# A change to a kernel

A Trainium2 kernel in Tile. Each change is traced through the code before it is run; then its result is given, and at the end why.

## The inputs

From the reference program:

~~~python
D_MODEL = 2048
BATCH = 1
SEQ = 256
DEPTH = 1
N_ATT_HEADS = 8
HEAD_DIM = 128
ATT_WIDTH = N_ATT_HEADS * HEAD_DIM
MOBA_BLOCK = 256
MOBA_TOPK = 3
Q_CHUNK = 128
N_SGU_GROUPS = 8
SGU_GROUP_DIM = 128
SGU_WIDTH = N_SGU_GROUPS * SGU_GROUP_DIM
SGU_CHUNK = 128
IN_SPLITS = (ATT_WIDTH, ATT_WIDTH, ATT_WIDTH, ATT_WIDTH,
             SGU_WIDTH, SGU_WIDTH, SGU_WIDTH,
             D_MODEL, D_MODEL)
IN_WIDTH = 4 * ATT_WIDTH + 3 * SGU_WIDTH + 2 * D_MODEL
EPS = 1e-6
NEG_INF = -1e30
kernel_name = "hybrid_moba_gmlp_gated_layer"
_drawn_inputs = setup_inputs
def setup_inputs(seed: int = 0) -> dict:
    key = jax.random.key(seed)
    ks = jax.random.split(key, 12)
    f32 = jnp.float32
    x = jax.random.normal(ks[0], (BATCH, SEQ, D_MODEL), f32)
    norm_g = 1.0 + 0.02 * jax.random.normal(ks[1], (DEPTH, D_MODEL), f32)
    w_in = jax.random.normal(ks[2], (DEPTH, D_MODEL, IN_WIDTH), f32) * D_MODEL ** -0.5
    q_norm_g = 1.0 + 0.02 * jax.random.normal(ks[3], (DEPTH, HEAD_DIM), f32)
    k_norm_g = 1.0 + 0.02 * jax.random.normal(ks[4], (DEPTH, HEAD_DIM), f32)
    sgu_norm_g = 1.0 + 0.02 * jax.random.normal(ks[5], (DEPTH, SGU_GROUP_DIM), f32)
    w_spatial = jax.random.normal(ks[6], (DEPTH, N_SGU_GROUPS, SGU_CHUNK, SGU_CHUNK), f32) * SGU_CHUNK ** -0.5
    b_spatial = 1.0 + 0.1 * jax.random.normal(ks[7], (DEPTH, N_SGU_GROUPS, SGU_CHUNK), f32)
    w_proj_a = jax.random.normal(ks[8], (DEPTH, ATT_WIDTH, D_MODEL), f32) * ATT_WIDTH ** -0.5
    w_proj_b = jax.random.normal(ks[9], (DEPTH, SGU_WIDTH, D_MODEL), f32) * SGU_WIDTH ** -0.5
    w_out = jax.random.normal(ks[10], (DEPTH, D_MODEL, D_MODEL), f32) * D_MODEL ** -0.5
    return {"x": x, "norm_g": norm_g, "w_in": w_in, "q_norm_g": q_norm_g,
            "k_norm_g": k_norm_g, "sgu_norm_g": sgu_norm_g, "w_spatial": w_spatial,
            "b_spatial": b_spatial, "w_proj_a": w_proj_a, "w_proj_b": w_proj_b,
            "w_out": w_out}
def setup_inputs(seed=0):
    import zlib
    import numpy as np
    out = dict(_drawn_inputs(seed))
    spreads = {}
    factors = {'norm_g': 6.342, 'q_norm_g': 8.0, 'k_norm_g': 8.0, 'sgu_norm_g': 8.0, 'b_spatial': 2.845}
    for name, (base, spread) in spreads.items():
        noise = np.random.default_rng([zlib.crc32(name.encode()), seed]).standard_normal(out[name].shape)
        drawn = base * np.exp(spread * noise) if base else spread * noise
        out[name] = __import__('jax').numpy.asarray(drawn.astype(out[name].dtype))
    for name, factor in factors.items():
        out[name] = (out[name] * factor).astype(out[name].dtype)
    return out
~~~

## The kernel

This version passes the check below.

~~~python
from contextlib import ExitStack
import numpy as np
import concourse.bacc as bacc
import concourse.bass as bass
import concourse.tile as tile
from concourse import mybir
from concourse.bass_utils import run_bass_kernel_spmd
from concourse.masks import make_identity
from concourse._compat import with_exitstack
F32 = mybir.dt.float32
F32R = mybir.dt.float32r
BF16 = mybir.dt.bfloat16
U8 = mybir.dt.uint8
AF = mybir.ActivationFunctionType
ALU = mybir.AluOpType
AX = mybir.AxisListType
P = 128
S = 256
D = 2048
KT = D // P
H = 8
EPS = 1e-6
NEG_INF = -1e30
ATT_SCALE = P ** -0.5
WORDS = 2048
B = 512
COLS = {"q": 0, "k": 1024, "v": 2048, "za": 3072, "ub": 4096, "vb": 5120, "zb": 6144,
        "ga": 7168, "gb": 9216}
SK = (0, 1, 2, 3)
MIXED = (4, 5, 0, 1, 6, 2, 3, 7)
GATE = (5, 0, 1, 6, 2, 3, 4, 7)
OUT = ((0, 1, 4, 2, 5, 3, 6, 7), (4, 0, 1, 5, 2, 3, 6, 7))
FIRST = (0, 1, 4, 5, 6, 2, 3, 7)
FIRST_SK = (2, 3)
NVEC = KT + 2 + H
def schedule():
    s = []
    def quad(name, c, order):
        s.extend(("quad", name, c, kp, n) for n, kp in enumerate(order))
    quad("q", 0, FIRST)
    for name in ("k", "v", "za", "vb", "ub", "zb"):
        quad(name, 0, MIXED)
    for c in range(4):
        quad("g", c, GATE)
        s.extend(("proj", "proj", c, q, q) for q in range(4))
    for c in range(2):
        quad("out", c, OUT[c])
    return s
@with_exitstack
def hybrid_layer_kernel(
    ctx: ExitStack,
    tc: tile.TileContext,
    w: bass.AP,
    xT: bass.AP,
    x: bass.AP,
    wsT: bass.AP,
    sg: bass.AP,
    out: bass.AP,
):
    nc = tc.nc
    G = schedule()
    NG = len(G)
    const = ctx.enter_context(tc.tile_pool(name="const", bufs=1))
    big = ctx.enter_context(tc.tile_pool(name="big", bufs=10))
    unit = ctx.enter_context(tc.tile_pool(name="unit", bufs=10))
    wpool = ctx.enter_context(tc.tile_pool(name="wpool", bufs=6))
    small = ctx.enter_context(tc.tile_pool(name="small", bufs=4))
    psum = ctx.enter_context(tc.tile_pool(name="psum", bufs=1, space=bass.MemoryType.PSUM))
    def slot(dtype, name):
        return big.tile([P, WORDS], dtype, tag="big", name=name)
    def u(name, dtype=F32):
        return unit.tile([P, B], dtype, tag="u", name=name)
    def bank(b, name):
        return psum.tile([P, B], F32, tag=f"b{b}", name=name)
    def f(ap):
        return ap.bitcast(F32)
    raw, wh, wl, th, tl = {}, {}, {}, {}, {}
    def strassen(i):
        if i >= NG or G[i][0] != "quad":
            return False
        if G[i][1] == G[0][1]:
            return G[i][3] in FIRST_SK
        return G[i][3] in SK or (G[i][1] == "g" and G[i][3] == 4)
    def load_piece(i, a, b):
        nc.sync.dma_start(raw[i][:, a:b], w[i, :, a:b])
    def new_raw(i):
        raw[i] = wpool.tile([P, WORDS], F32, tag="raw", bufs=4, name=f"raw{i}")
    def load(i, pieces=1):
        if i >= NG:
            return
        new_raw(i)
        n = WORDS // pieces
        for a in range(pieces):
            load_piece(i, a * n, (a + 1) * n)
    def halve(h, l, r):
        nc.scalar.copy(h, r)
        nc.vector.tensor_tensor(l, r, f(h), op=ALU.subtract)
    def split(i, pieces=1, js=None):
        if i >= NG:
            return
        r = raw[i]
        if not strassen(i):
            if i not in wh:
                wh[i] = wpool.tile([P, WORDS], F32R, tag="wh", bufs=3, name=f"wh{i}")
                wl[i] = wpool.tile([P, WORDS], F32R, tag="wl", bufs=3, name=f"wl{i}")
            n = WORDS // pieces
            for j in js or range(pieces):
                sl = slice(j * n, (j + 1) * n)
                halve(wh[i][:, sl], wl[i][:, sl], r[:, sl])
            return
        t = wpool.tile([P, WORDS], F32, tag="raw", bufs=4, name=f"t{i}")
        two = t[:, 0:2 * B].rearrange("p (a n) -> p a n", a=2)
        nc.vector.tensor_tensor(two, r[:, B:3 * B].rearrange("p (a n) -> p a n", a=2),
                                r[:, None, 0:B].to_broadcast([P, 2, B]), op=ALU.add)
        nc.vector.tensor_tensor(t[:, 2 * B:3 * B], t[:, 0:B], r[:, 2 * B:3 * B], op=ALU.add)
        nc.vector.tensor_tensor(t[:, 3 * B:], t[:, 2 * B:3 * B], r[:, 3 * B:], op=ALU.add)
        wh[i] = wpool.tile([P, 3 * B], F32R, tag="whp", bufs=2, name=f"whp{i}")
        wl[i] = wpool.tile([P, 3 * B], F32R, tag="wlp", bufs=2, name=f"wlp{i}")
        th[i] = wpool.tile([P, WORDS], F32R, tag="wh", bufs=3, name=f"th{i}")
        tl[i] = wpool.tile([P, WORDS], F32R, tag="wl", bufs=3, name=f"tl{i}")
        a, b = slice(0, 2 * B), slice(2 * B, WORDS)
        nc.scalar.copy(wh[i], r[:, B:])
        for sl in (a, b):
            nc.scalar.copy(th[i][:, sl], t[:, sl])
        nc.vector.tensor_tensor(wl[i], r[:, B:], f(wh[i]), op=ALU.subtract)
        for sl in (a, b):
            nc.vector.tensor_tensor(tl[i][:, sl], t[:, sl], f(th[i][:, sl]), op=ALU.subtract)
    X = {}
    def heads(ap):
        return ap.rearrange("p (h d) -> p h d", d=P)
    xv = const.tile([P, NVEC + S], F32, name="xv")
    vec = xv[:, 0:NVEC]
    xt = [slot(F32, f"xt{i}").rearrange("p (k t) -> p k t", t=S) for i in range(2)]
    xu_h, xu_l = [], []
    def load_x(p0, p1):
        nc.sync.dma_start(xt[p0 // 8][:, p0 % 8:(p1 - 1) % 8 + 1, :],
                          xT[:, NVEC + p0 * S:NVEC + p1 * S].rearrange("p (k t) -> p k t", t=S))
    new_raw(0)
    nc.sync.dma_start(xv, xT[:, 0:NVEC + S])
    load_piece(0, 0, B)
    load_piece(0, B, 2 * B)
    load_x(1, 2)
    load_piece(0, 2 * B, WORDS)
    load_x(2, 4)
    load(1, pieces=2)
    load_x(8, 10)
    load(2, pieces=2)
    load_x(10, 12)
    load(3, pieces=2)
    load_x(12, 14)
    load_x(4, 8)
    load_x(14, 16)
    def load_nat():
        X["xn"] = [slot(F32, f"xnat{m}") for m in range(2)]
        for m in range(2):
            nc.sync.dma_start(X["xn"][m], x[m * P:(m + 1) * P, :])
    for i in range(2):
        xu_h.append(slot(F32R, f"xuh{i}").rearrange("p (k t) -> p k t", t=S))
        xu_l.append(slot(F32R, f"xul{i}").rearrange("p (k t) -> p k t", t=S))
    warm = unit.tile([P, B], BF16, tag="u", name="warm")
    nc.vector.memset(warm, 0.0)
    ps_w = bank(0, "ps_w")
    for _ in range(8):
        nc.tensor.matmul(ps_w, warm[:, 0:P], warm, start=True, stop=True)
    def split_x(kp, js=None):
        i, a = kp // 4, 2 * (kp % 4)
        for j in js or range(2):
            src = xv[:, NVEC:] if kp + j == 0 else xt[i][:, a + j, :]
            nc.scalar.activation(xt[i][:, a + j, :], src, AF.Copy, scale=vec[:, 2 * kp + j:2 * kp + j + 1])
        sl = slice(a + js[0], a + js[0] + 1) if js else slice(a, a + 2)
        src = xt[i][:, sl, :]
        nc.scalar.copy(xu_h[i][:, sl, :], src)
        nc.vector.tensor_tensor(xu_l[i][:, sl, :], src, f(xu_h[i][:, sl, :]), op=ALU.subtract)
    ident = const.tile([P, P], F32, name="ident")
    make_identity(nc, ident)
    mhalf = const.tile([P, 8], F32, name="mhalf")
    nc.gpsimd.memset(mhalf, -0.5)
    tri_f = u("tri_f").rearrange("p (h t) -> p h t", t=P)
    nc.gpsimd.memset(tri_f, 1.0)
    nc.gpsimd.affine_select(out=tri_f, in_=tri_f, pattern=[[0, 4], [-1, P]], base=0,
                            channel_multiplier=1, compare_op=ALU.is_ge, fill=0.0)
    tri = const.tile([P, 4, P], U8, name="tri")
    nc.gpsimd.tensor_copy(tri, tri_f)
    gain = const.tile([P, P], F32, name="gain")
    def load_mix():
        X["ws"] = [u(f"ws{c}") for c in range(2)]
        for c in range(2):
            t = heads(X["ws"][c])
            nc.sync.dma_start(t, wsT[:, 4 * c:4 * c + 4, :])
            nc.gpsimd.affine_select(out=t, in_=t, pattern=[[0, 4], [1, P]], base=0,
                                    channel_multiplier=-1, compare_op=ALU.is_ge, fill=0.0)
        nc.sync.dma_start(gain, bass.AP(tensor=sg.tensor, offset=sg.offset, ap=[[0, P], [1, P]]))
    rstd = const.tile([P, 2], F32, name="rstd")
    ssum = const.tile([P, 2], F32, name="ssum")
    def rsqrt(dst, src, n, count):
        ms = small.tile([P, 8], F32, tag="ms", name="ms")
        nc.vector.tensor_scalar(ms[:, :n], src, 1.0 / count, EPS, op0=ALU.mult, op1=ALU.add)
        nc.gpsimd.tensor_tensor(dst, ms[:, :n], mhalf[:, :n], op=ALU.pow)
    def stats():
        for m in range(2):
            t = X["xn"][m]
            nc.scalar.activation(t, t, AF.Square, accum_out=ssum[:, m:m + 1])
        rsqrt(rstd, ssum, 2, D)
    def spare(t):
        return t.rearrange("p (k h) t -> p k h t", h=2)[:, :, 0, P:]
    def forms_4():
        Fs = u("F4").rearrange("p (a k t) -> p a k t", a=4, t=P)
        four_forms(Fs, xt[1][:, 0:2, :])
        X["F4"] = Fs[:, :, 0]
    def halves_4():
        nc.scalar.copy(spare(xu_h[0]), X["F4"])
        nc.vector.tensor_tensor(spare(xu_l[0]), X["F4"], f(spare(xu_h[0])), op=ALU.subtract)
    def forms(src, name):
        Fs = slot(F32, f"F{name}").rearrange("p (a k t) -> p a k t", a=4, t=P)
        four_forms(Fs, src)
        X["F", name] = Fs
    def four_forms(Fs, src):
        X4 = src.rearrange("p (k h) t -> p k h t", h=2)
        a11, a12, a21, a22 = X4[:, :, 0, 0:P], X4[:, :, 1, 0:P], X4[:, :, 0, P:], X4[:, :, 1, P:]
        F = [Fs[:, a] for a in range(4)]
        nc.vector.tensor_tensor(F[0], a22, a21, op=ALU.subtract)
        nc.vector.scalar_tensor_tensor(F[1], F[0], -1.0, a11, op0=ALU.mult, op1=ALU.subtract)
        nc.vector.tensor_tensor(F[2], a11, a21, op=ALU.subtract)
        nc.vector.tensor_tensor(F[3], a12, F[1], op=ALU.add)
    def halves_f(name):
        Fh = X["Fh", name] = slot(F32R, f"Fh{name}").rearrange("p (a k t) -> p a k t", a=4, t=P)
        Fl = X["Fl", name] = slot(F32R, f"Fl{name}").rearrange("p (a k t) -> p a k t", a=4, t=P)
        nc.scalar.copy(Fh, X["F", name])
        nc.vector.tensor_tensor(Fl, X["F", name], f(Fh), op=ALU.subtract)
    def three(acc, hi, lo, bh, bl, start, stop, first=False):
        order = ((lo, bh), (hi, bh), (hi, bl))
        if first:
            order = ((hi, bh), (lo, bh), (hi, bl))
        for n, (a, b) in enumerate(order):
            nc.tensor.matmul(acc, a, b, start=(start and n == 0), stop=(stop and n == 2))
    BLK = {"12": 0, "11": 1, "22": 2, "21": 3}
    def direct(L, hs, ls, i, kp, start, stop):
        t, a = kp // 4, 2 * (kp % 4)
        order = [(c, kh) for c in range(4) for kh in range(2)]
        if i == 0:
            order = [(c, kh) for kh in range(2) for col in (1, 0) for c in (col, 2 + col)]
        for c, kh in order:
            r, col = c // 2, c % 2
            hi = hs[t][:, a + kh, r * P:(r + 1) * P]
            lo = ls[t][:, a + kh, r * P:(r + 1) * P]
            o = BLK[f"{kh + 1}{col + 1}"] * B
            three(L[c], hi, lo, wh[i][:, o:o + B], wl[i][:, o:o + B], start[c == 3] and kh == 0, stop and kh == 1,
                  first=(i == 0))
    def seven(E, L, i, kp, first, last, started, hs, ls, Fh, Fl):
        a = 2 * (kp % 4)
        def A(kh, r):
            return hs[kp // 4][:, a + kh, r * P:(r + 1) * P], ls[kp // 4][:, a + kh, r * P:(r + 1) * P]
        def Fm(n):
            if kp == 4:
                return spare(hs[0])[:, n], spare(ls[0])[:, n]
            return Fh[:, n, kp, :], Fl[:, n, kp, :]
        def W(b):
            o = (BLK[b] - 1) * B
            return wh[i][:, o:o + B], wl[i][:, o:o + B]
        def T(n):
            return th[i][:, n * B:(n + 1) * B], tl[i][:, n * B:(n + 1) * B]
        for acc, (hi, lo), (bh, bl) in ((L[0], A(1, 0), W("21")), (L[1], Fm(3), W("22")), (E[0], A(0, 0), W("11")),
                                       (E[3], Fm(0), T(0)), (E[2], Fm(2), T(1)), (E[1], Fm(1), T(2)),
                                       (L[2], A(1, 1), T(3))):
            three(acc, hi, lo, bh, bl, first if any(acc is e for e in E) else not started, last and any(acc is e for e in E))
    def early(E, name, res=None):
        c11, h, c22, c12 = (u(f"{name}_{n}") for n in ("c11", "h", "c22", "c12"))
        nc.scalar.copy(c11, E[0])
        nc.vector.tensor_tensor(h, E[1], c11, op=ALU.add)
        nc.vector.tensor_tensor(c12, E[3], h, op=ALU.add)
        nc.vector.tensor_tensor(h, E[2], h, op=ALU.add)
        nc.vector.tensor_tensor(c22, E[3], h, op=ALU.add)
        if res:
            for t, r, op in ((c11, res[0], ALU.add), (c12, res[1], ALU.subtract), (h, res[2], ALU.add),
                             (c22, res[3], ALU.subtract)):
                nc.vector.tensor_tensor(t, t, r, op=op)
        return c11, c12, h, c22
    def final_one(L, e, j, sl=slice(0, B)):
        nc.vector.tensor_tensor(e[j][:, sl], L[j][:, sl], e[j][:, sl], op=ALU.subtract if j % 2 else ALU.add)
    def final(L, e):
        for j in range(4):
            final_one(L, e, j)
        c11, c12, h, c22 = e
        return [[c11, c12], [h, c22]]
    def sums(C, name):
        r = [1.0, 1.0] if name == "vb" else [rstd[:, m:m + 1] for m in range(2)]
        for m in range(2):
            for c in range(2):
                ss = small.tile([P, 4], F32, tag="ss", bufs=8, name="ss")
                junk = u("junk")
                for h in range(4):
                    sl = slice(h * P, (h + 1) * P)
                    nc.scalar.activation(junk[:, sl], C[m][c][:, sl], AF.Square, scale=r[m],
                                         accum_out=ss[:, h:h + 1])
                rs = small.tile([P, 4], F32, tag="rs", bufs=8, name="rs")
                rsqrt(rs, ss, 4, P)
                if name != "vb":
                    nc.gpsimd.tensor_scalar(rs, rs, r[m], None, op0=ALU.mult)
                X["rs", name, m, c] = rs
    def norm_qk(name):
        C = X[name]
        for m in range(2):
            for c in range(2):
                for h in range(4):
                    sl = C[m][c][:, h * P:(h + 1) * P]
                    nc.scalar.activation(sl, sl, AF.Copy, scale=X["rs", name, m, c][:, h:h + 1])
    def norm_v():
        C = X["vb"]
        for m in range(2):
            for c in range(2):
                for h in range(4):
                    sl = C[m][c][:, h * P:(h + 1) * P]
                    nc.scalar.activation(sl, sl, AF.Copy, scale=X["rs", "vb", m, c][:, h:h + 1])
                t = heads(C[m][c])
                nc.vector.tensor_tensor(t, t, gain[:, None, :].to_broadcast([P, 4, P]), op=ALU.mult)
    def func(name, fn):
        for m in range(2):
            for c in range(2):
                nc.scalar.activation(X[name][m][c], X[name][m][c], fn, scale=rstd[:, m:m + 1])
    def transpose4(b, src, name):
        ps = bank(b, name)
        for h in range(4):
            nc.tensor.transpose(ps[:, h * P:(h + 1) * P], src[:, h * P:(h + 1) * P], ident)
        return ps.rearrange("p (h t) -> p h t", t=P)
    def turn_qk(name, banks):
        dst = X[name + "T"] = slot(F32, name + "T").rearrange("p (h t) -> p h t", t=S)
        col = KT + (0 if name == "q" else 1)
        for n, (m, c) in enumerate(((0, 0), (1, 0), (0, 1), (1, 1))):
            ps = transpose4(banks[n], X[name][m][c], f"ps_{name}T{m}{c}")
            nc.scalar.activation(dst[:, 4 * c:4 * c + 4, m * P:(m + 1) * P], ps, AF.Copy, scale=vec[:, col:col + 1])
    def score(banks):
        X["S1"] = slot(F32, "S1").rearrange("p (h t) -> p h t", t=S)
        for hg in range(2):
            X["S0", hg] = u(f"S0{hg}").rearrange("p (h t) -> p h t", t=P)
            nc.gpsimd.memset(X["S0", hg], NEG_INF)
        nc.gpsimd.memset(X["S1"][:, :, P:], NEG_INF)
        qT, kT = X["qT"], X["kT"]
        n = 0
        for hg in range(2):
            for c, b in ((0, 0), (1, 0), (1, 1)):
                ps = bank(banks[n % 4], f"ps_s{c}{hg}{b}")
                n += 1
                for h in range(4):
                    nc.tensor.matmul(ps[:, h * P:(h + 1) * P], qT[:, 4 * hg + h, c * P:(c + 1) * P],
                                     kT[:, 4 * hg + h, b * P:(b + 1) * P], start=True, stop=True)
                pv = ps.rearrange("p (h t) -> p h t", t=P)
                dst = X["S0", hg] if c == 0 else X["S1"][:, 4 * hg:4 * hg + 4, b * P:(b + 1) * P]
                if b < c:
                    nc.scalar.copy(dst, pv)
                else:
                    nc.vector.copy_predicated(dst, tri, pv)
    def softmax(hg):
        for c in range(2):
            s = X["S0", hg] if c == 0 else X["S1"][:, 4 * hg:4 * hg + 4, :]
            mx = small.tile([P, 4], F32, tag="mx", name="mx")
            nc.vector.reduce_max(mx, s, axis=AX.X)
            nm = small.tile([P, 4], F32, tag="nm", name="nm")
            nc.vector.tensor_scalar_mul(nm, mx, -ATT_SCALE)
            sm = small.tile([P, 4], F32, tag="sm", name="sm")
            for h in range(4):
                nc.scalar.activation(s[:, h, :], s[:, h, :], AF.Exp, bias=nm[:, h:h + 1], scale=ATT_SCALE,
                                     accum_out=sm[:, h:h + 1])
            rc = X["rc", c, hg] = small.tile([P, 4], F32, tag="rc", bufs=4, name="rc")
            nc.vector.reciprocal(rc, sm)
    def turn_p(hg, banks):
        pt = X["PT", hg] = slot(F32, f"PT{hg}")[:, 0:12 * P].rearrange("p (n h t) -> p n h t", n=3, t=P)
        for n, (c, b) in enumerate(((0, 0), (1, 0), (1, 1))):
            s = X["S0", hg] if c == 0 else X["S1"][:, 4 * hg:4 * hg + 4, :]
            ps = bank(banks[n], f"ps_p{hg}{n}")
            for h in range(4):
                nc.tensor.transpose(ps[:, h * P:(h + 1) * P], s[:, h, b * P:(b + 1) * P], ident)
            nc.scalar.activation(pt[:, n], ps.rearrange("p (h t) -> p h t", t=P), AF.Copy, scale=rstd[:, b:b + 1])
    def attend(hg, banks):
        v, pt = X["v"], X["PT", hg]
        for c in range(2):
            ps = bank(banks[c], f"ps_a{hg}{c}")
            for h in range(4):
                sl = slice(h * P, (h + 1) * P)
                nc.tensor.matmul(ps[:, sl], pt[:, c, h, :], v[0][hg][:, sl], start=True, stop=(c == 0))
                if c == 1:
                    nc.tensor.matmul(ps[:, sl], pt[:, 2, h, :], v[1][hg][:, sl], start=False, stop=True)
            za = X["za"][c][hg]
            for h in range(4):
                sl = slice(h * P, (h + 1) * P)
                nc.scalar.activation(za[:, sl], za[:, sl], AF.Copy, scale=X["rc", c, hg][:, h:h + 1])
            nc.vector.tensor_tensor(za, ps, za, op=ALU.mult)
    def mix(banks):
        for c in range(2):
            for m in range(2):
                vn = X["vb"][m][c]
                ps = bank(banks[2 * c + m], f"ps_m{c}{m}")
                for j in range(4):
                    sl = slice(j * P, (j + 1) * P)
                    nc.tensor.matmul(ps[:, sl], X["ws"][c][:, sl], vn[:, sl], start=True, stop=True)
                for j in range(4):
                    sl = slice(j * P, (j + 1) * P)
                    g = KT + 2 + 4 * c + j
                    nc.scalar.activation(vn[:, sl], ps[:, sl], AF.Identity, bias=vec[:, g:g + 1])
    def spatial():
        for m in range(2):
            for c in range(2):
                nc.vector.tensor_tensor(X["ub"][m][c], X["ub"][m][c], X["vb"][m][c], op=ALU.mult)
    def gate_b():
        for m in range(2):
            for c in range(2):
                nc.vector.tensor_tensor(X["zb"][m][c], X["zb"][m][c], X["ub"][m][c], op=ALU.mult)
    def halves(dst_h, dst_l, ps):
        nc.scalar.copy(dst_h, ps)
        nc.vector.tensor_tensor(dst_l, ps, f(dst_h), op=ALU.subtract)
    def turn_z(name, banks):
        X[name + "h"] = slot(F32R, name + "h").rearrange("p (k t) -> p k t", t=S)
        X[name + "l"] = slot(F32R, name + "l").rearrange("p (k t) -> p k t", t=S)
        for n, (m, c) in enumerate(((0, 0), (1, 0), (0, 1), (1, 1))):
            ps = transpose4(banks[n % len(banks)], X[name][m][c], f"ps_{name}{m}{c}")
            d = (slice(None), slice(4 * c, 4 * c + 4), slice(m * P, (m + 1) * P))
            halves(X[name + "h"][d], X[name + "l"][d], ps)
    def turn_m(c, banks):
        i = c % 2
        for a in ("mh", "ml") + (("mf",) if i == 0 else ()):
            if (a, i) not in X:
                X[a, i] = slot(F32 if a == "mf" else F32R, f"{a}{i}").rearrange("p (k t) -> p k t", t=S)
        for m in range(2):
            ps = transpose4(banks[m % len(banks)], X["m", c][m], f"ps_mT{c}{m}")
            d = (slice(None), slice(c // 2, 8, 2), slice(m * P, (m + 1) * P))
            if i == 0:
                nc.scalar.copy(X["mf", i][d], ps)
            if i == 0 and c == 0 and m == 1:
                continue
            halves(X["mh", i][d], X["ml", i][d], ps)
    def merge(c, Y):
        g = X["g", c]
        for m in range(2):
            nc.vector.tensor_tensor(g[m][0], Y[m], g[m][0], op=ALU.mult)
        for m in range(2):
            nc.vector.tensor_tensor(g[m][1], Y[2 + m], g[m][1], op=ALU.mult)
            nc.vector.tensor_tensor(g[m][0], g[m][0], g[m][1], op=ALU.add)
        X["m", c] = [g[0][0], g[1][0]]
    def mm_rows(acc, hl, i, kts, k0, first, last, by_row=False):
        order = [(kk, m) for kk in range(4) for m in range(2)]
        if by_row:
            order = [(kk, m) for m in range(2) for kk in range(4)]
        for kk, m in order:
            hi, lo = hl(k0 + kk, m)
            three(acc[m], hi, lo, wh[i][:, kk * B:(kk + 1) * B], wl[i][:, kk * B:(kk + 1) * B],
                  first and kk == 0, last and kk == 3)
    xres = {}
    def load_res(c):
        xres[c] = [u(f"xres{c}{j}") for j in range(4)]
        for j, t in enumerate(xres[c]):
            m, o = j // 2, (2 * c + j % 2) * B
            nc.scalar.dma_start(t, x[m * P:(m + 1) * P, o:o + B])
    def post_out(c, L, e):
        for j in range(4):
            m, o = j // 2, (2 * c + j % 2) * B
            pieces = 2 if (c, j) == (1, 3) else 1
            n = B // pieces
            for a in range(pieces):
                sl = slice(a * n, (a + 1) * n)
                final_one(L, e, j, sl)
                nc.sync.dma_start(out[m * P:(m + 1) * P, o + a * n:o + (a + 1) * n], e[j][:, sl])
    first = {}
    for i, g in enumerate(G):
        first.setdefault((g[1], g[2]), i)
    later = {}
    def at(i, fn, *a):
        later.setdefault(i, []).append((fn, a))
    free = {}
    def aux(fn, *a, n0=0, n1=4):
        fn(*a, free["banks"][n0:n1])
    i0 = first["q", 0]
    at(i0 + 2, lambda: forms(xt[0], "x"))
    at(i0 + 2, halves_f, "x")
    at(i0 + 3, forms_4)
    at(i0 + 3, load_nat)
    at(i0 + 6, stats)
    at(i0 + 20, halves_4)
    i0 = first["k", 0]
    at(i0 + 1, sums, None, "q")
    at(i0 + 3, norm_qk, "q")
    i0 = first["v", 0]
    at(i0 + 0, turn_qk, "q", None)
    at(i0 + 1, sums, None, "k")
    at(i0 + 3, norm_qk, "k")
    i0 = first["za", 0]
    at(i0 + 0, turn_qk, "k", None)
    at(i0 + 1, score, None)
    at(i0 + 2, softmax, 0)
    at(i0 + 2, softmax, 1)
    i0 = first["vb", 0]
    at(i0 + 0, turn_p, 0, None)
    at(i0 + 0, turn_p, 1, None)
    at(i0 + 0, func, "za", AF.Silu)
    at(i0 + 1, attend, 0, None)
    at(i0 + 1, attend, 1, None)
    at(i0 + 3, load_mix)
    i0 = first["ub", 0]
    at(i0 + 0, turn_z, "za", None)
    at(i0 + 1, func, "vb", AF.Gelu_apprx_tanh)
    at(i0 + 2, sums, None, "vb")
    at(i0 + 4, norm_v)
    i0 = first["zb", 0]
    at(i0 + 0, mix, None)
    at(i0 + 1, func, "ub", AF.Gelu_apprx_tanh)
    at(i0 + 2, spatial)
    i0 = first["g", 0]
    at(i0 + 1, func, "zb", AF.Silu)
    at(i0 + 2, gate_b)
    at(first["proj", 0] + 0, turn_z, "zb", "late")
    at(first["proj", 3] + 1, turn_m, 0, "L01")
    at(first["proj", 3] + 1, turn_m, 2, "L23")
    at(first["proj", 3] + 2, lambda: forms(X["mf", 0], "m"))
    at(first["proj", 3] + 2, halves_f, "m")
    at(first["proj", 3] + 2, turn_m, 1, "L01")
    at(first["out", 0] + 0, turn_m, 3, "L3")
    at(first["out", 0] + 0, load_res, 0)
    at(first["out", 1] - 1, load_res, 1)
    ordered = ExitStack()
    ordered.enter_context(tc.manual_schedule(engines={mybir.EngineType.Activation, mybir.EngineType.DVE}))
    split_x(0, [0])
    split(0, 4, [0])
    split(0, 4, [1])
    split_x(0, [1])
    split(0, 4, [2])
    split(0, 4, [3])
    split_x(FIRST[1])
    split(1, 4)
    split_x(FIRST[2])
    def fac(name):
        if name == "out":
            return [X.get(("mh", i)) for i in range(2)], [X.get(("ml", i)) for i in range(2)]
        return xu_h, xu_l
    def direct22(i):
        return any(not strassen(j) for j in range(i - G[i][4], i))
    E, L = [0, 2, 4, 3], [1, 5, 6, 7]
    e = None
    for i, (kind, name, c, kp, n) in enumerate(G):
        if i == 8:
            ordered.close()
        if i:
            load(i + 3)
        split(i + 2, 2 if i < 2 else 1)
        for pair in {0: FIRST[3:4], 1: FIRST[4:7], 3: FIRST[7:]}.get(i, ()):
            split_x(pair)
        if kind == "quad":
            if n == 0:
                if i and G[i - 1][0] == "quad":
                    E, L = L, E
                Lt = [bank(b, f"acc_{name}{c}_{j}") for j, b in enumerate(L[:3])]
                Et = None
            if len(Lt) == 3 and not strassen(i):
                Lt.append(bank(L[3], f"acc_{name}{c}_3"))
            if strassen(i) and Et is None:
                Et = [bank(b, f"seven_{name}{c}_{j}") for j, b in enumerate(E)]
            if strassen(i):
                sk = FIRST_SK if i < 8 else SK
                last = 4 if name == "g" else sk[-1]
                f8 = "m" if name == "out" else "x"
                seven(Et, Lt, i, kp, kp == sk[0], kp == last, n > 0, *fac(name), X["Fh", f8], X["Fl", f8])
                if kp == last:
                    e = early(Et, f"{name}{c}", xres.get(c) if name == "out" else None)
            else:
                direct(Lt, *fac(name), i, kp, (n == 0, not direct22(i)), n == 7)
            if n == 7:
                if name == "out":
                    post_out(c, Lt, e)
                elif name == "g":
                    X["g", c] = final(Lt, e)
                    for m in range(2):
                        for j in range(2):
                            nc.scalar.activation(X["g", c][m][j], X["g", c][m][j], AF.Sigmoid,
                                                 scale=rstd[:, m:m + 1])
                else:
                    X[name] = final(Lt, e)
        elif kind == "proj":
            if n % 2 == 0:
                Y = (Y if n else []) + [bank(E[n + m], f"y{n}_{c}{m}") for m in range(2)]
            z = ("za", "zb")[n // 2]
            def hl(k, m):
                return (X[z + "h"][:, k, m * P:(m + 1) * P], X[z + "l"][:, k, m * P:(m + 1) * P])
            mm_rows(Y[n // 2 * 2:], hl, i, None, 4 * (n % 2), n % 2 == 0, n % 2 == 1)
            if n == 3:
                merge(c, Y)
        for fn, a in later.pop(i, []):
            a = list(a)
            if fn is sums:
                a[0] = X[a[1]]
            elif a and fn in (turn_qk, score, turn_p, attend, turn_z, mix, turn_m):
                if a[-1] is None:
                    a[-1] = list(E)
                    if fn is turn_p and a[0] == 1:
                        a[-1] = [E[3], E[0], E[1]]
                    if fn is attend:
                        a[-1] = E[2 * a[0]:]
                elif a[-1] == "late":
                    a[-1] = E[2:4]
                elif a[-1] == "L01":
                    a[-1] = L[0:2]
                elif a[-1] == "L23":
                    a[-1] = L[2:4]
                elif a[-1] == "L3":
                    a[-1] = L[3:4]
            fn(*a)
def weight_stream(w_in, w_proj_a, w_proj_b, w_out):
    g = []
    wi = w_in.reshape(KT, P, -1)
    wo = w_out.reshape(KT, P, -1)
    pa = w_proj_a.reshape(8, P, -1)
    pb = w_proj_b.reshape(8, P, -1)
    for kind, name, c, kp, n in schedule():
        if kind == "quad":
            if name == "g":
                c0 = [COLS["ga"] + c * B, COLS["gb"] + c * B]
            elif name == "out":
                c0 = [2 * c * B, (2 * c + 1) * B]
            else:
                c0 = [COLS[name], COLS[name] + B]
            src = wo if name == "out" else wi
            blk = {f"{a + 1}{b + 1}": src[kp + 8 * a, :, c0[b]:c0[b] + B] for a in range(2) for b in range(2)}
            g.append(np.concatenate([blk["12"], blk["11"], blk["22"], blk["21"]], axis=1))
        else:
            q = n % 2
            g.append((pa, pb)[n // 2][4 * q:4 * q + 4, :, c * B:(c + 1) * B].transpose(1, 0, 2).reshape(P, WORDS))
    return np.ascontiguousarray(np.stack(g))
def kernel(x, norm_g, w_in, q_norm_g, k_norm_g, sgu_norm_g, w_spatial, b_spatial,
           w_proj_a, w_proj_b, w_out):
    x = np.asarray(x)
    xs = x[0]
    pair = [kp + 8 * h for kp in range(8) for h in range(2)]
    ins = {
        "w": weight_stream(*(np.asarray(a)[0] for a in (w_in, w_proj_a, w_proj_b, w_out))),
        "xT": np.ascontiguousarray(np.concatenate(
            [np.asarray(norm_g)[0].reshape(KT, P)[pair].T, np.asarray(q_norm_g)[0][:, None],
             np.asarray(k_norm_g)[0][:, None], np.asarray(b_spatial)[0].T,
             xs.reshape(S, KT, P)[:, pair].transpose(2, 1, 0).reshape(P, KT * S)], axis=1)),
        "x": np.ascontiguousarray(xs),
        "wsT": np.ascontiguousarray(np.asarray(w_spatial)[0].transpose(2, 0, 1)),
        "sg": np.ascontiguousarray(np.asarray(sgu_norm_g)[0]),
    }
    nc = bacc.Bacc("TRN2", target_bir_lowering=False, num_devices=1)
    args = [nc.dram_tensor(f"in_{n}", a.shape, mybir.dt.from_np(a.dtype), kind="ExternalInput").ap()
            for n, a in ins.items()]
    args.append(nc.dram_tensor("out_0", (S, D), F32, kind="ExternalOutput").ap())
    with tile.TileContext(nc) as tc:
        hybrid_layer_kernel(tc, *args)
    r = run_bass_kernel_spmd(nc, [{f"in_{n}": a for n, a in ins.items()}], core_ids=[0])
    return r.results[0]["out_0"].reshape(x.shape)
~~~

## The check

Each version is built for the chip and then run in the instruction-level simulator with its race detector on. The run must end, and the outputs must be finite and agree with the reference within bounds. A version can fail by a data race, a semaphore race, a deadlock, NaN or inf, wrong values, a read of memory that it has not written, or a refusal by the build. The simulator fills memory that was never written with NaN and refuses most reads of bytes that still belong to an earlier tile. Tile gives a tile its slot at its first write; tiles of one tag take their slots in the order in which the code first writes them, while other ready work may be reordered; a deadlock over slots is found when the kernel is built.

## Change 1, to the kernel above

~~~diff
--- before.py
+++ after.py
@@ -32,6 +32,7 @@
 OUT = ((0, 1, 4, 2, 5, 3, 6, 7), (4, 0, 1, 5, 2, 3, 6, 7))
 FIRST = (0, 1, 4, 5, 6, 2, 3, 7)
 FIRST_SK = (2, 3)
+FIVE = ("vb", "g")
 NVEC = KT + 2 + H
 def schedule():
     s = []
@@ -39,7 +40,7 @@
         s.extend(("quad", name, c, kp, n) for n, kp in enumerate(order))
     quad("q", 0, FIRST)
     for name in ("k", "v", "za", "vb", "ub", "zb"):
-        quad(name, 0, MIXED)
+        quad(name, 0, GATE if name in FIVE else MIXED)
     for c in range(4):
         quad("g", c, GATE)
         s.extend(("proj", "proj", c, q, q) for q in range(4))
@@ -80,7 +81,7 @@
             return False
         if G[i][1] == G[0][1]:
             return G[i][3] in FIRST_SK
-        return G[i][3] in SK or (G[i][1] == "g" and G[i][3] == 4)
+        return G[i][3] in SK or (G[i][1] in FIVE and G[i][3] == 4)
     def load_piece(i, a, b):
         nc.sync.dma_start(raw[i][:, a:b], w[i, :, a:b])
     def new_raw(i):
@@ -553,7 +554,7 @@
                 Et = [bank(b, f"seven_{name}{c}_{j}") for j, b in enumerate(E)]
             if strassen(i):
                 sk = FIRST_SK if i < 8 else SK
-                last = 4 if name == "g" else sk[-1]
+                last = 4 if name in FIVE else sk[-1]
                 f8 = "m" if name == "out" else "x"
                 seven(Et, Lt, i, kp, kp == sk[0], kp == last, n > 0, *fac(name), X["Fh", f8], X["Fl", f8])
                 if kp == last:
~~~

### Trace

1. The diff, in order.
 - `FIVE = ("vb", "g")`: a new Python constant.
 - `schedule()`: `vb` takes order `GATE` (5,0,1,6,2,3,4,7) instead of `MIXED` (4,5,0,1,6,2,3,7). This alters the stream order of `w` and the tags `raw`, `wh`, `wl`, `whp`, `wlp`.
 - `strassen`: `vb` pair 4 becomes a seven-product step, touching `th`/`tl` and `spare(xu_h[0])`, `spare(xu_l[0])`.
 - `last`: 4 for `vb`, so `early` runs after pair 4 (n=6). This touches the `Et` banks and four `u` tiles.

2. Host order. `weight_stream` iterates the same `schedule()`, so blocks and `kp` agree. Indices: q 0–7, k 8–15, v 16–23, za 24–31, vb 32–39, ub 40–47. At vb, i=32 is pair 5 (direct), 33 pair 0 (seven), 34 pair 1, 35 pair 6 (direct), 36 pair 2, 37 pair 3, 38 pair 4 (seven, last), 39 pair 7 (direct).

3. Are the pair-4 forms present at i=38? `at(i0 + 20, halves_4)` with q's i0=0 writes `spare(xu_h[0])` and `spare(xu_l[0])` at i=20, from `F4` made at i=3. Those bytes are the A(0,1) blocks of pairs 0–3. `seven` reads only A(1,0), A(0,0) and A(1,1); the direct uses of pairs 0 and 1 lie in q. Values are in place, and pair 4's own rows sit in `xu_h[1]`.

4. Accumulation flags. At n=0 `direct` starts all four L banks, with `direct22(32)` false over an empty range. `seven` then gets `started = n > 0`, and so never restarts L. Et starts at `kp == sk[0]`=0 (i=33) and stops at `kp == last`=4 (i=38). At i=35 `direct22` is true because j=32 is direct. The sums are consistent.

5. When is Et taken, against the jobs that borrow E? `if strassen(i) and Et is None: Et = [bank(b, ...) for j, b in enumerate(E)]` now fires at i=33; under `MIXED` it fired at n=2, i=34. The jobs follow the matmuls of the same i. At i=32, `turn_p` borrows E before Et, as required. At i=33, `at(i0 + 1, attend, 0, None)` and `attend, 1` take `E[2 * a[0]:]`, but `seven` at i=33 has already written all four Et tiles. The psum pool has `bufs=1` per bank tag.

6. Consequence on the banks. `ps_a00` and `ps_a01` need E[0], E[1]; `ps_a10`, `ps_a11` need E[2], E[3]. Each follows Et in its tag and gets a slot only once that Et tile has its last reader, which lies in `early` at i=38. That alone only postpones attend, because later `seven` matmuls can go ahead. Does `early` itself need anything from attend?

7. Count `u` (`bufs=10`) at that point. v holds four tiles, whose last readers are the attend matmuls `v[0][hg]`, `v[1][hg]`. za holds four, written by attend and read by `turn_z` at i=40. `S0` pairs end with `turn_p` at i=32, `F4` ends at i=20, and `junk` tiles are finished. So 8 are held.

8. Without anything else, two slots would remain: `c11` and `h` would fit, freeing E[0] and E[1], attend(0) would run on those and free two v tiles, then `c12` and `c22` would fit. This chain would survive, so the two spare slots decide.

9. `at(i0 + 3, load_mix)` runs at i=35: `X["ws"] = [u(f"ws{c}") for c in range(2)]`, written by `nc.sync.dma_start(t, wsT...)`. Tiles of one tag are first written in code order, so ws0 and ws1 precede `c11` of i=38. They stay until `mix` at the start of zb. Total 4 + 4 + 2 = 10: full.

10. Follow it to the end. `nc.scalar.copy(c11, E[0])` needs an eleventh slot. The earliest releases are v tiles, which need attend(0) or attend(1). Attend(0) needs Et[0], released only after that same copy into `c11`. Attend(1) needs Et[2] and Et[3], released still later in `early`. za's release needs attend as well, and ws's needs `mix`, which needs vb. The cycle is closed: c11 → v → ps_a → Et[0] → c11. Reordering other work cannot break it, since both tag orders are fixed.

11. Remaining place: in g, the same `GATE` order has only `func` and `gate_b` at +1 and +2, which borrow no bank. No second fault there.

12. Weighing: arithmetic, forms and flags hold. The slot cycle across the `u` tag and the E banks is certain on every schedule and would be met while the kernel is built. The forecast is a deadlock.

Verdict before the run: it deadlocks (chance of passing: 3 in 100).

### Result

The version deadlocked.

~~~text
DeadlockException: Deadlock detected!
Tile ps_a00_1736 (needed by I-1737, InstMatmult from kernel.py::380) is waiting for a slot of tag 'b0' of pool 'psum' (bufs=1); all of that tag's slots are held by seven_vb0_0_1711.
Tile ps_a01_1746 (needed by I-1747, InstMatmult from kernel.py::380) is waiting for a slot of tag 'b2' of pool 'psum' (bufs=1); all of that tag's slots are held by seven_vb0_1_1712.
Tile ps_a10_1760 (needed by I-1761, InstMatmult from kernel.py::380) is waiting for a slot of tag 'b4' of pool 'psum' (bufs=1); all of that tag's slots are held by seven_vb0_2_1713.
Tile ps_a11_1770 (needed by I-1771, InstMatmult from kernel.py::380) is waiting for a slot of tag 'b3' of pool 'psum' (bufs=1); all of that tag's slots are held by seven_vb0_3_1714.
Tile vb0_c11_1959 (needed by I-1963, InstTensorCopy from kernel.py::269) is waiting for a slot of tag 'u' of pool 'unit' (bufs=10); all of that tag's slots are held by v0_c11_1166, v0_c12_1169, v0_c22_1168, v0_h_1167, ws0_1861, ws1_1862, za0_c11_1566, za0_c12_1569, za0_c22_1568, za0_h_1567.
Tile th43_2084 (needed by I-2087, InstTensorCopy from kernel.py::125) is waiting for a slot of tag 'wh' of pool 'wpool' (bufs=3); all of that tag's slots are held by th42_2010, wh40_1934, wh41_1970.
Tile whp45_2197 (needed by I-2201, InstTensorCopy from kernel.py::123) is waiting for a slot of tag 'whp' of pool 'wpool' (bufs=2); all of that tag's slots are held by whp42_2008, whp43_2082.
Tile t45_2193 (needed by I-2194, InstTensorTensor from kernel.py::114) is waiting for a slot of tag 'raw' of pool 'wpool' (bufs=4); all of that tag's slots are held by raw44_2076, raw45_2120, raw46_2191, t43_2078.
If the tiles on a line above must be live at the same time, raise bufs= for their tag or give some of them another tag.
  line 644, in kernel: with tile.TileContext(nc) as tc:
~~~

## Trying a fix

Steps 5 to 10 found this: `ps_a00`, `ps_a01`, `ps_a10` and `ps_a11` wait on tags b0, b2, b4 and b3, held by `seven_vb0_0` to `seven_vb0_3`, while `vb0_c11` waits on tag 'u', full with four `v0`, four `za0` and two `ws`.

~~~diff
--- before.py
+++ after.py
@@ -492,6 +492,6 @@
     at(i0 + 0, turn_p, 1, None)
     at(i0 + 0, func, "za", AF.Silu)
-    at(i0 + 1, attend, 0, None)
-    at(i0 + 1, attend, 1, None)
+    at(i0 + 0, attend, 0, None)
+    at(i0 + 0, attend, 1, None)
     at(i0 + 3, load_mix)
     i0 = first["ub", 0]
~~~

At i=32 both `attend` jobs follow `turn_p` and `func`, so their four bank tiles precede `Et` of i=33 and need only finished work. The v tiles are then released, and `u` holds za 4, ws 2 and vb 4, exactly 10. Each E bank serves `turn_p`, then `attend`, then `Et`, without a cycle. The remaining risk is rounding from the added seven-product pair in `vb`, or a slot order that the first fault hid; both look small. Chance of passing: 88 in 100.

The patched version passed the check.

The run confirms that the build ends and the values agree with `attend` at i=32; the patched version was not run on a chip. The patch cures the fault and keeps the change whole. In code order, no `vb` matmuls now stand between `turn_p` and `attend`. By step 8, moving `load_mix` past `early` would be another place to mend; no run tested it.

## Why change 1 failed

A bank tag with `bufs=1` passes from tile to tile in the order of first writes, so a job that borrows E banks has to be placed before the step that takes `Et`, unless the read-out of the `Et` tiles in the banks it borrows can finish without it. The rule comes from the check's description and the code. Before the change `MIXED` put two direct pairs first in `vb`, so `Et` came at i=34, after `attend`.

On a chip. The build stops while the instructions are being ordered, so no program exists and nothing reaches a chip.

The trace in hindsight. The forecast was right. Step 5 decided it, by comparing the i at which `Et` is taken with the i at which `attend` borrows E; steps 7, 9 and 10 closed the cycle by their count of `u`, and these hold. Step 8's claim that two spare slots would let the chain survive agrees with the order of reads in `early`, but was not run. The first run says nothing on steps 3 and 4, since the build stopped before any values existed. The patched version keeps the lines they examine and passed, which bears them out. Step 11's finding of no second fault agrees with that pass too.

To carry over. When a reordering makes an accumulator group take its PSUM banks earlier, check which side jobs borrow those same `bufs=1` banks between that step and the read-out, and whether the read-out's own output tiles need slots that only those jobs free.
